# A change to a kernel

A Trainium2 kernel in Tile for eight cores. Each change is traced through the code before it is run; then its result is given, and at the end why.

## The inputs

From the reference program:

~~~python
D_MODEL = 1024
BATCH = 1
SEQ = 2048
DEPTH = 1
CHUNK = 64
N_META = 16
HEAD_DIM = 64
N_Q_HEADS = 16
N_KV_HEADS = 2
Q_PER_KV = N_Q_HEADS // N_KV_HEADS
ATTN_WIDTH = N_Q_HEADS * HEAD_DIM
KV_WIDTH = N_KV_HEADS * HEAD_DIM
WINDOW = 128
WINDOW_CHUNKS = WINDOW // CHUNK
ROT_DIM = HEAD_DIM // 4
ROPE_THETA = 500000.0
POOL_WINDOWS = (2, 4, 8, 16)
N_POOL_GROUPS = len(POOL_WINDOWS)
POOL_WIDTH = D_MODEL
POOL_GROUP_DIM = POOL_WIDTH // N_POOL_GROUPS
MIX_WIDTH = ATTN_WIDTH + POOL_WIDTH
SPLIT_SIZES = (ATTN_WIDTH, KV_WIDTH, KV_WIDTH, ATTN_WIDTH, POOL_WIDTH, POOL_WIDTH)
IN_WIDTH = sum(SPLIT_SIZES)
SPLIT_POINTS = tuple(int(s) for s in np.cumsum(SPLIT_SIZES)[:-1])
EPS = 1e-6
NEG_INF = -1e30
kernel_name = "hymba_swa_sink_pool_hybrid"
_drawn_inputs = setup_float32
def setup_float32(seed: int = 0) -> dict:
    key = jax.random.key(0)
    ks = jax.random.split(key, 9)
    f32 = jnp.float32
    x = jax.random.normal(ks[0], (BATCH, SEQ, D_MODEL), f32)
    meta_tokens = jax.random.normal(ks[1], (N_META, D_MODEL), f32)
    norm_gain = 1.0 + 0.02 * jax.random.normal(ks[2], (DEPTH, D_MODEL), f32)
    w_in = jax.random.normal(ks[3], (DEPTH, D_MODEL, IN_WIDTH), f32) * (D_MODEL ** -0.5)
    attn_sinks = jax.random.normal(ks[4], (DEPTH, N_Q_HEADS), f32)
    w_pool = jax.random.normal(ks[5], (DEPTH, N_POOL_GROUPS, POOL_GROUP_DIM, POOL_GROUP_DIM), f32) * (POOL_GROUP_DIM ** -0.5)
    pool_scale = 1.0 + 0.1 * jax.random.normal(ks[6], (DEPTH, POOL_WIDTH), f32)
    w_out = jax.random.normal(ks[7], (DEPTH, MIX_WIDTH, D_MODEL), f32) * (MIX_WIDTH ** -0.5)
    final_norm_gain = 1.0 + 0.02 * jax.random.normal(ks[8], (D_MODEL,), f32)
    return {"x": x, "meta_tokens": meta_tokens, "norm_gain": norm_gain, "w_in": w_in,
            "attn_sinks": attn_sinks, "w_pool": w_pool, "pool_scale": pool_scale,
            "w_out": w_out, "final_norm_gain": final_norm_gain}
def setup_float32(seed=0):
    import zlib
    import numpy as np
    out = dict(_drawn_inputs(seed))
    spreads = {}
    factors = {'meta_tokens': 2.77, 'norm_gain': 5.472, 'attn_sinks': 8.0, 'final_norm_gain': 2.996}
    for name, (base, spread) in spreads.items():
        noise = np.random.default_rng([zlib.crc32(name.encode()), seed]).standard_normal(out[name].shape)
        drawn = base * np.exp(spread * noise) if base else spread * noise
        out[name] = jnp.asarray(drawn.astype(out[name].dtype))
    for name, factor in factors.items():
        out[name] = (out[name] * factor).astype(out[name].dtype)
    return out
def setup_inputs():
    return {k: jnp.asarray(v).astype(jnp.bfloat16) for k, v in setup_float32(0).items()}
~~~

## The kernel

This version passes the check below.

~~~python
import numpy as np
import ml_dtypes
from concourse import mybir, bass
from concourse.libnrt import PhysicalAddress
import concourse.libnrt as libnrt
BF = mybir.dt.bfloat16
F32 = mybir.dt.float32
ALU = mybir.AluOpType
ACTF = mybir.ActivationFunctionType
AX = mybir.AxisListType
E = mybir.EngineType
EPS = 1e-6
NC_ = 352
KH, KQ, KM = 0, 64, 320
ZH, ZQ, ZM, ZN = 0, 64, 320, 384
NS = 128
def input_shard_spec():
    return {}
def core_table():
    half = 8
    inv = 500000.0 ** (-np.arange(half, dtype=np.float64) * (2.0 / 16))
    tab = np.zeros((8, 128, 2 * NC_ + 128), np.float32)
    perm = np.zeros((128, 128))
    for p in range(128):
        d = p % 64
        q = p + 8 if d < 8 else (p - 8 if d < 16 else p)
        perm[q, p] = 1.0
    tab[:, :, 2 * NC_:] = perm
    stab = np.zeros((8, 128, NS + 2), np.float32)
    for r in range(8):
        pos = np.zeros(NC_)
        pos[KQ:KM] = 16 + 256 * r + np.arange(256)
        pos[KH:KQ] = (16 + 256 * r - 64 + np.arange(64)) if r else np.arange(64) % 16
        pos[KM:KM + 16] = np.arange(16)
        ang = pos[None, :] * inv[:, None]
        C = np.ones((128, NC_))
        S = np.zeros((128, NC_))
        for kv in range(2):
            b = kv * 64
            C[b:b + 8] = np.cos(ang)
            C[b + 8:b + 16] = np.cos(ang)
            S[b:b + 8] = -np.sin(ang)
            S[b + 8:b + 16] = np.sin(ang)
        tab[r, :, 0:NC_] = C
        tab[r, :, NC_:2 * NC_] = S
        sel = np.zeros((128, NS))
        for j in range(64):
            sel[j if r else 64 + j % 16, j] = 1.0
        for j in range(16):
            for w in range(2):
                sel[64 + j, 64 + 32 * w + j] = 1.0
        stab[r, :, 0:NS] = sel
        stab[r, :, NS + 1] = 1.0
        if r == 0:
            stab[r, 0:64, NS] = -1e30
            stab[r, 0:64, NS + 1] = -3.0
    return tab.astype(ml_dtypes.bfloat16), stab.astype(ml_dtypes.bfloat16)
CW = {}
def const_table():
    parts = []
    off = 0
    def add(name, arr):
        nonlocal off
        CW[name] = (off, arr.shape[1])
        off += arr.shape[1]
        parts.append(arr)
    p = np.arange(128)
    selm = np.zeros((128, 32))
    selm[:, 0:16] = 1.0
    add("selm", selm)
    mask8 = np.zeros((128, 8, 64))
    for pp in range(128):
        mask8[pp, pp % 8, :] = 1.0
    add("mask8", mask8.reshape(128, 512))
    for n in (64, 32):
        add(f"fold{n}", (p[:, None] % n == p[None, :n]).astype(np.float32))
    return np.concatenate(parts, axis=1).astype(ml_dtypes.bfloat16)
def target_of(arm, r0=0):
    return PhysicalAddress.from_phys(
        libnrt.logical_to_physical_core_id(arm.logical - arm.logical % 8 + r0, arm.node_id_4), node_id=arm.node_id_4
    )
def arrivals(arm):
    tot = 0
    for r in range(1, 8):
        a = target_of(arm, r)
        tot += bin(libnrt.get_dma_mask_from_physical(a.phys, arm.pa.phys)).count("1")
    return tot
def kernel(tc, ins, outs):
    nc = tc.nc
    out = outs[0]
    ctab = const_table()
    ptab, stab = core_table()
    cdram = nc.inline_tensor(ctab, name="const_tab")
    sdram = nc.inline_tensor(stab, name="sel_tab")
    pdram = nc.inline_tensor(ptab, name="core_tab")
    from contextlib import ExitStack
    with ExitStack() as st:
        sb = st.enter_context(tc.sbuf_pool(name="sb", bufs=1))
        wk = st.enter_context(tc.sbuf_pool(name="wk", bufs=2))
        psum = st.enter_context(tc.psum_pool(name="psum", bufs=4))
        psuml = st.enter_context(tc.psum_pool(name="psuml", bufs=4))
        def T(shape, dt, name, tag=None):
            return sb.tile(shape, dt, name=name, tag=tag) if tag else sb.tile(shape, dt, name=name)
        def PS(name, shape=(128, 512), dt=F32):
            return psum.tile(list(shape), dt, name=name, tag="ps")
        def PL(name, shape=(128, 512), dt=F32):
            return psuml.tile(list(shape), dt, name=name, tag="pl")
        st.enter_context(tc.manual_schedule(engines={E.PE, E.DVE, E.Activation, E.Pool}))
        x = ins["x"]
        win, wout, wpool = ins["w_in"], ins["w_out"], ins["w_pool"]
        pid = nc.sync.partition_id()
        xt = [T([128, 1024], BF, "xt0"), T([128, 1024], BF, "xt1"), T([128, 1024], BF, "xt2")]
        NCA = 0
        cst = T([128, ctab.shape[1]], BF, "cst")
        ident = T([128, 128], BF, "ident")
        ones = T([128, 128], BF, "ones")
        nc.vector.memset(ones[:], 1.0)
        pt = T([128, ptab.shape[2]], BF, "pt")
        st_ = T([128, stab.shape[2]], BF, "st_")
        def C(name):
            o, n = CW[name]
            return cst[:, o:o + n]
        def wcols(t, o, name, c0, n, eng=None, k0=0, k1=8):
            (eng or nc.sync).dma_start(out=t[:, k0:k1, o:o + n], in_=win[0, 128 * k0:128 * k1, c0:c0 + n].rearrange("(k p) n -> p k n", p=128))
        def wslab(name, c0, n):
            t = T([128, 8, n], BF, name, tag=name + "_")
            wcols(t, 0, name, c0, n)
            return t
        wq = [T([128, 8, 512], BF, f"wq{i}", tag=f"wq{i}_") for i in range(2)]
        wcols(wq[0], 0, "wq0", 0, 256, nc.scalar, 0, 5)
        nc.sync.dma_start(out=xt[0][:], in_=x[0, bass.ds(pid * 256, 128), :])
        gna = T([8, 128], BF, "gna")
        gps = T([8, 128], BF, "gps")
        nc.gpsimd.dma_start(out=gna[:], in_=ins["norm_gain"][0, :].rearrange("(k p) -> k p", p=128))
        nc.gpsimd.affine_select(out=ident[:], in_=ones[:], pattern=[[-1, 128]], compare_op=ALU.is_equal, fill=0.0, base=0, channel_multiplier=1)
        ident = ident[:]
        nc.sync.dma_start(out=xt[1][:], in_=x[0, bass.ds(pid * 256 + 128, 128), :])
        wcols(wq[0], 0, "wq0", 0, 256, None, 5, 8)
        nc.gpsimd.dma_start(out=xt[2][64:80, :], in_=ins["meta_tokens"][:, :])
        nc.sync.dma_start(out=st_[:], in_=sdram[bass.ds(pid, 1), :, :].rearrange("o p f -> (o p) f"))
        nc.sync.dma_start(out=xt[2][0:64, :], in_=x[0, bass.ds((pid * 256 + 1984) % 2048, 64), :])
        nc.gpsimd.dma_start(out=gps[:], in_=ins["pool_scale"][0, :].rearrange("(k p) -> k p", p=128))
        wkv = wslab("wkv", 1024, 256)
        wcols(wq[0], 256, "wq0", 256, 256)
        nc.sync.dma_start(out=pt[:], in_=pdram[bass.ds(pid, 1), :, :].rearrange("o p f -> (o p) f"))
        wcols(wq[1], 0, "wq1", 512, 512)
        sk = T([128, 16], BF, "sk")
        nc.sync.dma_start(out=sk[:], in_=ins["attn_sinks"][0, :].partition_broadcast(128))
        wu = [wslab("wu0", 2304, 512), wslab("wu1", 2816, 512)]
        nc.sync.dma_start(out=cst[:, NCA:], in_=cdram[:, NCA:])
        wg = [wslab("wg0", 1280, 512), wslab("wg1", 1792, 512)]
        wgp = [wslab("wgp0", 3328, 512), wslab("wgp1", 3840, 512)]
        wp = T([128, 4, 2, 256], BF, "wp")
        nc.sync.dma_start(out=wp[:], in_=wpool[0].rearrange("g (k p) d -> p g k d", p=128))
        woa = T([128, 8, 1024], BF, "woa")
        wor = wout[0]
        nc.sync.dma_start(out=woa[:], in_=wor[0:1024, :].rearrange("(k p) n -> p k n", p=128))
        wop = [T([128, 4, 1024], BF, "wop0"), T([128, 4, 1024], BF, "wop1")]
        for hh in range(2):
            nc.sync.dma_start(out=wop[hh][:], in_=wor[1024 + 512 * hh:1536 + 512 * hh, :].rearrange("(k p) n -> p k n", p=128))
        PIECES = [(0, 64), (64, 32), (96, 32), (128, 32), (160, 32), (192, 32), (224, 32)]
        xs, fgs = [], {}
        for i, (r0, n) in enumerate(PIECES):
            w = 1024 * n // 128
            xs.append(T([128, w], BF, f"xs{i}"))
            for g in range(128 // n):
                nc.sync.dma_start(out=xs[i][n * g:n * g + n, :], in_=x[0, bass.ds(pid * 256 + r0, n), w * g:w * g + w])
        for n in (64, 32):
            w = 1024 * n // 128
            fgs[n] = T([128, w], BF, f"fgs{n}")
            for g in range(128 // n):
                nc.sync.dma_start(out=fgs[n][n * g:n * g + n, :], in_=ins["final_norm_gain"][w * g:w * g + w].partition_broadcast(n))
        wz = T([128, 512], BF, "wz")
        nc.vector.memset(wz[:], 0.0)
        pwarm = PS("pwarm")
        def warm(n):
            for _ in range(n):
                nc.tensor.matmul(pwarm[:], wz[:, 0:128], wz[:], start=True, stop=True)
        warm(7)
        epst = T([128, 1], F32, "epst")
        nc.vector.memset(epst[:], EPS)
        mhalf = T([128, 1], F32, "mhalf")
        nc.vector.memset(mhalf[:], -0.5)
        zT = T([128, 8, ZN], BF, "zT", tag="zg")
        zN = T([128, 8, 272], BF, "zN")
        ss = T([128, 4], F32, "ss")
        sb2 = T([128, 4], F32, "sb2")
        rs = T([128, 4], F32, "rs")
        rsv = T([128, 4], F32, "rsv")
        nc.gpsimd.memset(rsv[:], 0.0)
        junk = T([128, 512], BF, "junk")
        junkv = T([128, 512], BF, "junkv")
        gains = T([128, 16], F32, "gains")
        selw = st_[0:80, 0:NS]
        def stats(t):
            n = 80 if t == 2 else 128
            nc.scalar.activation(junk[0:n, 0:512], xt[t][0:n, 0:512], ACTF.Square, scale=1.0 / 32, accum_out=ss[0:n, t:t + 1])
            nc.vector.scalar_tensor_tensor(junkv[0:n, 0:512], xt[t][0:n, 512:1024], 1.0 / 1024, xt[t][0:n, 512:1024], ALU.mult, ALU.mult, accum_out=sb2[0:n, t:t + 1])
        def rms(t):
            n = 80 if t == 2 else 128
            nc.vector.scalar_tensor_tensor(ss[0:n, t:t + 1], ss[0:n, t:t + 1], EPS, sb2[0:n, t:t + 1], ALU.add, ALU.add)
            nc.gpsimd.tensor_tensor(rs[0:n, t:t + 1], ss[0:n, t:t + 1], mhalf[0:n, :], ALU.pow)
        dhl = {}
        def diag(t):
            n = 80 if t == 2 else 128
            base = selw if t == 2 else ident
            dh = T([128, 128], BF, f"dh{t}")
            dl = T([128, 128], BF, f"dl{t}")
            nc.vector.tensor_scalar(dh[0:n, :], base, rs[0:n, t:t + 1], None, ALU.mult)
            nc.vector.scalar_tensor_tensor(dl[0:n, :], base, rs[0:n, t:t + 1], dh[0:n, :], ALU.mult, ALU.subtract)
            dhl[t] = (dh, dl)
        def flip(t):
            pf = PL if t else PS
            banks = [pf("pza", (128, 5, 128), BF) if t < 2 else pf("pza", (128, 4, 128)), pf("pzb", (128, 4, 128), BF if t < 2 else F32)]
            ka = 5 if t < 2 else 4
            for k in range(8):
                o = banks[0][:, k, :] if k < ka else banks[1][:, k - ka, :]
                xk = xt[t][0:80 if t == 2 else 128, k * 128:k * 128 + 128]
                if t == 2:
                    nc.tensor.matmul(o, xk, selw, start=True, stop=True)
                else:
                    nc.tensor.transpose(o, xk, ident)
            return banks, ka
        def dest(t, k0, k1):
            if t == 2:
                return zT[:, k0:k1, :].rearrange("p k (b c) -> p k b c", c=64)[:, :, 0:6:5, :]
            return zT[:, k0:k1, ZQ + t * 128:ZQ + t * 128 + 128]
        def evac(t, f):
            banks, ka = f
            ga = gains[:, 0:ka].unsqueeze(2)
            src = banks[0][:]
            if t == 2:
                ga = ga.unsqueeze(3).to_broadcast([128, ka, 2, 64])
                src = src.rearrange("p k (b c) -> p k b c", c=64)
            else:
                ga = ga.to_broadcast([128, ka, 128])
            nc.vector.tensor_tensor(dest(t, 0, ka), src, ga, ALU.mult)
            for k in range(ka, 8):
                src = banks[1][:, k - ka, :]
                if t == 2:
                    src = src.rearrange("p (b c) -> p b c", c=64)
                nc.scalar.mul(dest(t, k, k + 1).squeeze(1), src, gains[:, k:k + 1])
        stats(0)
        g16 = PL("g16", (128, 8), BF)
        nc.tensor.transpose(g16[:, 0:8], gna[:], ident[0:8, 0:8])
        nc.vector.tensor_copy(gains[:, 0:8], g16[:, 0:8])
        f0 = flip(0)
        evac(0, f0)
        rms(0)
        f1 = flip(1)
        evac(1, f1)
        stats(1)
        rms(1)
        diag(0)
        qT = T([128, 8, 256], BF, "qT")
        qst = {}
        def proj_q(ip, mid=None):
            pq = (PL if ip == 1 else PS)("pq", (128, 2, 256))
            for s in range(2):
                if s and mid:
                    mid()
                m = 2 * ip + s
                for k in range(8):
                    nc.tensor.matmul(pq[:, s, :], wq[m // 4][:, k, (m % 4) * 128:(m % 4) * 128 + 128], zT[:, k, ZQ:ZM], start=k == 0, stop=k == 7)
            qst[ip] = pq
        pq = PS("pq", (128, 2, 256))
        for c0 in (0, 128):
            for m in range(2):
                for k in range(8):
                    nc.tensor.matmul(pq[:, m, c0:c0 + 128], wq[0][:, k, m * 128:m * 128 + 128], zT[:, k, ZQ + c0:ZQ + c0 + 128], start=k == 0, stop=k == 7)
        qst[0] = pq
        f2 = flip(2)
        stats(2)
        evac(2, f2)
        rms(2)
        diag(1)
        diag(2)
        Ct, St = pt[:, 0:NC_], pt[:, NC_:2 * NC_]
        V = T([128, 5, 128], BF, "V")
        VC = T([128, 128], BF, "VC")
        pv = PS("pv", (128, 3, 128))
        def v_window(w):
            for k in range(8):
                nc.tensor.matmul(pv[:, w, :], zT[:, k, 128 * w:128 * w + 128], wkv[:, k, 128:256], start=k == 0, stop=k == 7)
        pk = PS("pk", (128, NC_))
        def k_cols(c0, n):
            for k in range(8):
                nc.tensor.matmul(pk[:, c0:c0 + n], wkv[:, k, 0:128], zT[:, k, c0:c0 + n], start=k == 0, stop=k == 7)
        v_window(1)
        k_cols(KQ, 256)
        proj_q(1)
        pR = PL("pR", (128, ZN))
        R = T([128, ZN], F32, "R")
        for t in (0, 1):
            for i, d in enumerate(dhl[t]):
                nc.tensor.matmul(pR[:, ZQ + 128 * t:ZQ + 128 * t + 128], ones, d[:], start=i == 0, stop=i == 1)
        for c0, z0 in ((0, ZH), (64, ZM)):
            for i, d in enumerate(dhl[2]):
                nc.tensor.matmul(pR[:, z0:z0 + 64], ones[0:80, :], d[0:80, c0:c0 + 64], start=i == 0, stop=i == 1)
        nc.scalar.copy(R[:], pR[:])
        v_window(0)
        v_window(2)
        for c0, n in ((KH, 64), (KM, 32)):
            k_cols(c0, n)
        kraw = T([128, NC_], BF, "kraw")
        nc.gpsimd.tensor_copy(rsv[0:64, 0:1], rs[0:64, 2:3])
        nc.gpsimd.tensor_copy(rsv[64:128, 0:1], rs[0:64, 0:1])
        nc.gpsimd.tensor_copy(rsv[0:64, 1:2], rs[64:128, 0:1])
        nc.gpsimd.tensor_copy(rsv[64:128, 1:2], rs[0:64, 1:2])
        nc.gpsimd.tensor_copy(rsv[0:64, 2:3], rs[64:128, 1:2])
        nc.gpsimd.tensor_copy(rsv[64:80, 2:3], rs[64:80, 2:3])
        nc.gpsimd.tensor_copy(rsv[96:112, 2:3], rs[64:80, 2:3])
        for w, dst in ((0, V[:, 0, :]), (1, V[:, 2, :]), (2, VC[:])):
            nc.scalar.mul(dst, pv[:, w, :], rsv[:, w:w + 1])
        def z_norm(kk):
            nc.gpsimd.tensor_tensor(zN[:, kk:kk + 2, :], zT[:, kk:kk + 2, ZQ - 16:ZM], R[:, ZQ - 16:ZM].unsqueeze(1).to_broadcast([128, 2, 272]), ALU.mult)
        kt1 = T([128, NC_], BF, "kt1")
        def k_raw():
            nc.vector.tensor_tensor(kraw[:], pk[:], R[:, 0:NC_], ALU.mult)
            nc.gpsimd.tensor_tensor(kt1[:], kraw[:], Ct, ALU.mult)
        def v_shift():
            nc.scalar.copy(V[0:64, 1, :], V[64:128, 0, :])
            nc.scalar.copy(V[64:128, 1, :], V[0:64, 2, :])
            nc.scalar.copy(V[0:64, 3, :], V[64:128, 2, :])
            nc.scalar.copy(V[64:128, 3, :], VC[0:64, :])
            nc.scalar.copy(V[64:128, 4, :], VC[64:128, :])
            nc.scalar.copy(V[0:64, 4, :], VC[64:128, :])
        kd = T([128, 2, NC_], BF, "kd")
        def rot_k():
            pk2 = PL("pk2", (128, NC_))
            nc.tensor.matmul(pk2[:], pt[:, 2 * NC_:], kraw[:], start=True, stop=True)
            kt2 = T([128, NC_], BF, "kt2")
            nc.vector.tensor_tensor(kt2[:], pk2[:], St, ALU.mult)
            for kv in range(2):
                b = 64 * kv
                nc.vector.tensor_tensor(kd[b:b + 64, kv, :], kt1[b:b + 64, :], kt2[b:b + 64, :], ALU.add)
            nc.scalar.copy(kd[64:128, 0, :], kd[0:64, 0, :])
            nc.scalar.copy(kd[0:64, 1, :], kd[64:128, 1, :])
        nM = T([128, 4, 32], BF, "nM")
        nc.gpsimd.memset(nM[:], 0.0)
        skn = T([128, 2, 2, 2, 4], F32, "skn")
        for hp in range(2):
            for cp in range(2):
                nc.gpsimd.tensor_scalar(skn[:, :, hp, cp, :], sk[:, hp::2].rearrange("p (a b) -> p a b", a=2), -1.0, None, ALU.mult)
        Cq = Ct[:, KQ:KM].unsqueeze(1).to_broadcast([128, 2, 256])
        Sq = St[:, KQ:KM].unsqueeze(1).to_broadcast([128, 2, 256])
        def raw_q(ip):
            pq = qst[ip]
            qraw = wk.tile([128, 2, 256], BF, name="qraw")
            nc.vector.tensor_tensor(qraw[:], pq[:], R[:, ZQ:ZM].unsqueeze(1).to_broadcast([128, 2, 256]), ALU.mult)
            qst[ip] = qraw
        def cos_q(ip):
            qraw = qst[ip]
            q1 = wk.tile([128, 2, 544], BF, name="q1", tag="f0")[:, :, 0:256]
            (nc.vector if ip < 2 else nc.gpsimd).tensor_tensor(q1, qraw[:], Cq, ALU.mult)
            qst[ip] = (qraw, q1)
        def perm_q(ip):
            pq2 = (PS if ip == 3 else PL)("pq2", (128, 2, 256))
            qraw = qst[ip][0] if type(qst[ip]) is tuple else qst[ip]
            nc.tensor.matmul(pq2[:], pt[:, 2 * NC_:], qraw[:], start=True, stop=True)
            qp[ip] = pq2
        def rot_q(ip):
            q2 = wk.tile([128, 2, 544], BF, name="q2", tag="f1")[:, :, 0:256]
            nc.vector.tensor_tensor(q2, qp[ip][:], Sq, ALU.mult)
            nc.vector.tensor_tensor(qT[:, 2 * ip:2 * ip + 2, :], qst[ip][1], q2, ALU.add)
        def perm_rot_q(ip):
            perm_q(ip)
            rot_q(ip)
        qp = {}
        z_norm(0)
        k_raw()
        raw_q(0)
        cos_q(0)
        raw_q(1)
        cos_q(1)
        def mid2():
            rot_k()
            perm_rot_q(0)
        proj_q(2, mid=mid2)
        z_norm(2)
        z_norm(4)
        z_norm(6)
        perm_q(1)
        raw_q(2)
        rot_q(1)
        cos_q(2)
        v_shift()
        proj_q(3)
        perm_q(2)
        raw_q(3)
        rot_q(2)
        cos_q(3)
        pooled = T([128, 8, 256], BF, "pooled")
        def u_group(g, mid=None):
            u = wk.tile([128, 2, 272], BF, name="u")
            for s in range(2):
                m = 2 * g + s
                pu = PS("pu", (128, 272))
                for k in range(8):
                    nc.tensor.matmul(pu[:], wu[m // 4][:, k, (m % 4) * 128:(m % 4) * 128 + 128], zN[:, k, :], start=k == 0, stop=k == 7)
                if g == 0:
                    nc.scalar.copy(u[:, s, :], pu[:])
                else:
                    nc.vector.tensor_copy(u[:, s, :], pu[:])
                if s == 0 and mid:
                    mid()
            po = pooled[:, 2 * g:2 * g + 2, :]
            if g == 0:
                nc.gpsimd.tensor_tensor(po, u[:, :, 15:271], u[:, :, 16:272], ALU.subtract)
                return
            cur, lo = u, 0
            for lev in range(g + 1):
                sh = 1 << lev
                nxt = wk.tile([128, 2, 272], F32, name=f"w{lev}", tag=f"f{lev % 2}")
                lo2 = lo + sh
                nc.gpsimd.tensor_tensor(nxt[:, :, lo2:272], cur[:, :, lo2:272], cur[:, :, lo2 - sh:272 - sh], ALU.add)
                cur, lo = nxt, lo2
            def finish():
                nc.vector.scalar_tensor_tensor(po, u[:, :, 16:272], -float(2 << g), cur[:, :, 16:272], ALU.mult, ALU.add)
            return finish
        mask8 = C("mask8").rearrange("p (a b) -> p a b", a=8)
        HS = [128, 2, 2, 2, 4]
        Mm, Mt, MS, nb, Lw, Lm, es = [T(HS, F32, n) for n in ("Mm", "Mt", "MS", "nb", "Lw", "Lm", "es")]
        dm = T([128, 2, 2, 8, 16], F32, "dm")
        je = T([128, 128], BF, "je")
        def meta_max(kv):
            psm = [PS("psm", (128, 2, 4, 16)) for _ in range(2)]
            for mm in range(4):
                for cp in range(2):
                    for par in range(2):
                        c = 2 * cp + par
                        for hp in range(2):
                            b = 64 * hp
                            nc.tensor.matmul(psm[hp][64 * par:64 * par + 64, cp, mm, :], qT[b:b + 64, 4 * kv + mm, 64 * c:64 * c + 64], kd[b:b + 64, kv, KM:KM + 16], start=True, stop=True)
            for hp in range(2):
                if kv == 0:
                    nc.scalar.copy(dm[:, kv, hp], psm[hp][:].rearrange("p a b c -> p (a b) c"))
                else:
                    nc.vector.tensor_copy(dm[:, kv, hp], psm[hp][:].rearrange("p a b c -> p (a b) c"))
                nc.vector.tensor_reduce(Mt[:, kv, hp], dm[:, kv, hp], AX.X, ALU.max)
            nc.vector.scalar_tensor_tensor(MS[:, kv], Mt[:, kv], -0.125, skn[:, kv], ALU.mult, ALU.min)
        def row_scores(kv, cp):
            ps_ = [PL("psr", (128, 4, 128)) for _ in range(2)]
            for mm in range(4):
                m = kv * 4 + mm
                for par in range(2):
                    c = 2 * cp + par
                    for hp in range(2):
                        b = 64 * hp
                        nc.tensor.matmul(ps_[hp][64 * par:64 * par + 64, mm, :], qT[b:b + 64, m, 64 * c:64 * c + 64], kd[b:b + 64, kv, KH + 64 * c:KH + 64 * c + 128], start=True, stop=True)
            for hp in range(2):
                nc.vector.tensor_reduce(Mm[:, kv, hp, cp], ps_[hp][:], AX.X, ALU.max)
                nc.vector.scalar_tensor_tensor(nb[:, kv, hp, cp], Mm[:, kv, hp, cp], -0.125, MS[:, kv, hp, cp], ALU.mult, ALU.min)
            def row_exp():
                for hp in range(2):
                    for mm in range(4):
                        nc.scalar.activation(je[:], ps_[hp][:, mm, :], ACTF.Exp, bias=nb[:, kv, hp, cp, mm:mm + 1], scale=0.125, accum_out=Lw[:, kv, hp, cp, mm:mm + 1])
            return row_exp
        def meta_d(kv):
            for hp in range(2):
                nc.vector.scalar_tensor_tensor(dm[:, kv, hp], dm[:, kv, hp], 0.125, nb[:, kv, hp].rearrange("p a b -> p (a b)").unsqueeze(2).to_broadcast([128, 8, 16]), ALU.mult, ALU.add)
        u_group(0)
        meta_max(0)
        row_scores(0, 0)()
        row_scores(0, 1)()
        u1 = u_group(1, mid=lambda: perm_rot_q(3))
        meta_d(0)
        u2 = u_group(2)
        meta_max(1)
        row_scores(1, 0)()
        u1()
        u3 = u_group(3)
        last_rows = row_scores(1, 1)
        meta_d(1)
        g16b = PS("g16b", (128, 8), BF)
        nc.tensor.transpose(g16b[:], gps[:], ident[0:8, 0:8])
        for g in range(4):
            nc.vector.tensor_scalar(gains[:, 8 + 2 * g:10 + 2 * g], g16b[:, 2 * g:2 * g + 2], 0.5 / (2 << g), None, ALU.mult)
        biasm = T([128, 1], F32, "biasm")
        nc.vector.tensor_copy(biasm[:], st_[:, NS:NS + 1])
        cm = T([128, 1], F32, "cm")
        nc.vector.tensor_copy(cm[:], st_[:, NS + 1:NS + 2])
        nc.scalar.activation(dm[:], dm[:], ACTF.Exp)
        nc.vector.tensor_tensor(es[:], nb[:], skn[:], ALU.subtract)
        nc.scalar.activation(es[:], es[:], ACTF.Exp)
        last_rows()
        nc.vector.tensor_reduce(Lm[:].rearrange("p a b c d -> p (a b c d)"), dm[:].rearrange("p a b c d -> p (a b c) d"), AX.X, ALU.add)
        c0 = [t[:].rearrange("p a b c d -> p (a b) c d")[:, :, 0, :] for t in (Lw, Lm)]
        c1 = [t[:].rearrange("p a b c d -> p (a b) c d")[:, :, 1, :] for t in (Lw, Lm)]
        nc.vector.scalar_tensor_tensor(c0[0], c0[1], cm[:], c0[0], ALU.mult, ALU.add)
        nc.vector.tensor_tensor(c1[0], c1[1], c1[0], ALU.add)
        nc.vector.tensor_tensor(Lw[:], Lw[:], es[:], ALU.add)
        nc.scalar.activation(Lw[:], Lw[:], ACTF.Ln, scale=2.0)
        nc.vector.tensor_tensor(nb[:], nb[:], Lw[:], ALU.subtract)
        for kv in range(2):
            nbj = nb[:, kv].rearrange("p a b c -> p (a b) c")
            nc.vector.tensor_scalar(nM[:, :, 4 * kv:4 * kv + 4], nbj, 8.0, None, ALU.mult)
            nc.vector.scalar_tensor_tensor(nM[:, :, 8 + 4 * kv:12 + 4 * kv], nbj, 8.0, nM[:, :, 4 * kv:4 * kv + 4], ALU.mult, ALU.subtract)
        gate = T([128, 16, 256], BF, "gate")
        last_th = [None]
        def gate_pair(m0):
            pg = PS("pg", (128, 2, 256))
            for s in range(2):
                m = m0 + s
                w = (wg if m < 8 else wgp)[(m % 8) // 4]
                for k in range(8):
                    nc.tensor.matmul(pg[:, s, :], w[:, k, (m % 4) * 128:(m % 4) * 128 + 128], zN[:, k, 16:272], start=k == 0, stop=k == 7)
            th = wk.tile([128, 2, 256], BF, name="th", tag="th")
            last_th[0] = th
            nc.scalar.activation(th[:], pg[:], ACTF.Tanh, scale=0.5)
            nc.vector.scalar_tensor_tensor(gate[:, m0:m0 + 2, :], th[:], 1.0, pg[:], ALU.add, ALU.mult)
        gate_pair(0)
        gate_pair(2)
        gate_pair(4)
        gate_pair(6)
        pnm = PL("pnm", (128, 128), BF)
        nc.tensor.transpose(pnm[:], nM[:].rearrange("p a b -> p (a b)"), ident)
        bd = [T([128, 8, 64], BF, f"bd{par}") for par in range(2)]
        for par in range(2):
            nc.vector.tensor_tensor(bd[par][:], pnm[:, par * 64:par * 64 + 64].unsqueeze(1).to_broadcast([128, 8, 64]), mask8, ALU.mult)
        PT = T([128, 4, 2, 8, 64], BF, "PT")
        PTm = T([128, 2, 8, 64], BF, "PTm")
        selm = C("selm")
        def key_scores(par):
            pst = {}
            for cp in range(2):
                for kv in range(2):
                    for hp in range(2):
                        c = 2 * cp + par
                        b = 64 * hp
                        if kv == 0:
                            pst[cp, hp] = PL("pst", (128, 8, 64))
                        nc.tensor.matmul(pst[cp, hp][:, 4 * kv:4 * kv + 4, :], kd[b:b + 64, kv, KH + 64 * c:KH + 64 * c + 128], qT[b:b + 64, 4 * kv:4 * kv + 4, 64 * c:64 * c + 64], start=kv == 0, stop=False, skip_group_check=True)
            for cp in range(2):
                for hp in range(2):
                    j = 2 * hp + cp
                    nc.tensor.matmul(pst[cp, hp][:], ones[32 * j:32 * j + 32, :], bd[par][32 * j:32 * j + 32, :, :], start=False, stop=True, skip_group_check=True)
            for cp in range(2):
                for hp in range(2):
                    c = 2 * cp + par
                    bias = biasm[:] if c == 0 else 0.0
                    nc.scalar.activation(PT[:, c, hp, :, :], pst[cp, hp][:], ACTF.Exp, bias=bias, scale=0.125)
        def meta_scores():
            pstm = [PL("pstm", (128, 8, 64)) for _ in range(2)]
            for kv in range(2):
                for c in range(4):
                    for hp in range(2):
                        b = 64 * hp
                        nc.tensor.matmul(pstm[hp][32 * c:32 * c + 32, 4 * kv:4 * kv + 4, :], kd[b:b + 64, kv, KM:KM + 32], qT[b:b + 64, 4 * kv:4 * kv + 4, 64 * c:64 * c + 64], start=kv == 0, stop=False, skip_group_check=True)
            for c in range(4):
                for hp in range(2):
                    j = 2 * hp + c // 2
                    nc.tensor.matmul(pstm[hp][32 * c:32 * c + 32, :, :], selm[32 * j:32 * j + 32, :], bd[c % 2][32 * j:32 * j + 32, :, :], start=False, stop=True, skip_group_check=True)
            for hp in range(2):
                nc.scalar.activation(PTm[:, hp, :, :], pstm[hp][:], ACTF.Exp, scale=0.125)
        gate_pair(8)
        key_scores(0)
        u2()
        gate_pair(10)
        key_scores(1)
        u3()
        meta_scores()
        gate_pair(12)
        gated = T([128, 16, 256], BF, "gated", tag="zg")
        def values(cs):
            po = {c: PL("po", (128, 8, 64)) for c in cs}
            for c in cs:
                for kv in range(2):
                    for hp in range(2):
                        nc.tensor.matmul(po[c][64 * hp:64 * hp + 64, 4 * kv:4 * kv + 4, :], V[:, c, 64 * kv:64 * kv + 64], PT[:, c, hp, 4 * kv:4 * kv + 4, :], start=kv == 0, stop=False, skip_group_check=True)
            for kv in range(2):
                for hp in range(2):
                    for c in cs:
                        nc.tensor.matmul(po[c][64 * hp:64 * hp + 64, 4 * kv:4 * kv + 4, :], V[32 * c:32 * c + 32, 4, 64 * kv:64 * kv + 64], PTm[32 * c:32 * c + 32, hp, 4 * kv:4 * kv + 4, :], start=False, stop=kv == 1, skip_group_check=True)
            for c in cs:
                nc.vector.tensor_tensor(gated[:, 0:8, 64 * c:64 * c + 64], po[c][:], gate[:, 0:8, 64 * c:64 * c + 64], ALU.mult)
        def pool_mix(g):
            pm = PS("pm", (128, 2, 256))
            for dh in range(2):
                for k in range(2):
                    nc.tensor.matmul(pm[:, dh, :], wp[:, g, k, dh * 128:dh * 128 + 128], pooled[:, 2 * g + k, :], start=k == 0, stop=k == 1)
            for dh in range(2):
                m = 2 * g + dh
                if g < 2:
                    ms = wk.tile([128, 2, 272], F32, name="ms", tag=f"f{dh}")[:, 0, 0:256]
                    nc.scalar.mul(ms, pm[:, dh, :], gains[:, 8 + m:9 + m])
                    nc.gpsimd.tensor_tensor(gated[:, 8 + m, :], ms, gate[:, 8 + m, :], ALU.mult)
                    continue
                nc.vector.scalar_tensor_tensor(gated[:, 8 + m, :], pm[:, dh, :], gains[:, 8 + m:9 + m], gate[:, 8 + m, :], ALU.mult, ALU.mult)
        values((0, 1))
        pool_mix(0)
        pool_mix(1)
        gate_pair(14)
        values((2, 3))
        pool_mix(2)
        pool_mix(3)
        sqd = T([128, 1], F32, "sqd")
        nc.scalar.activation(sqd[:], last_th[0][:, 0, 0:1], ACTF.Sqrt, bias=epst[:], scale=0.0)
        def wo(k):
            return woa[:, k, :] if k < 8 else wop[(k - 8) // 4][:, (k - 8) % 4, :]
        fold = {}
        for n in (64, 32):
            fold[n] = T([128, n], F32, f"fold{n}")
            nc.vector.tensor_copy(fold[n][:], C(f"fold{n}"))
        lnd = [T([128, 8, 512], BF, "land0", tag="wq0_")[:]]
        for tag in ("wq1_", "wu0_", "wu1_"):
            lp = T([128, 2, 8, 256], BF, "landp_" + tag, tag=tag)
            lnd += [lp[:, 0], lp[:, 1]]
        def post_a(i, pp):
            r0, n = PIECES[i]
            w = 8 * n
            hi = wk.tile([128, w], F32, name=f"hi{n}")
            si = wk.tile([128, 1], F32, name="si")
            if i == len(PIECES) - 1:
                hi = pp
            else:
                nc.vector.tensor_tensor(hi[:], pp[:], xs[i][:], ALU.add)
            nc.scalar.activation(junkv[:, 0:w], hi[:], ACTF.Square, scale=1.0 / 32, accum_out=si[:])
            if i == len(PIECES) - 1:
                nc.vector.tensor_tensor(hf[:], pp[:], fgs[n][:], ALU.mult)
            return hi, si
        def post_b(i, hi, si):
            n = PIECES[i][1]
            psi = PS("psi", (128, 1))
            for g in range(128 // n):
                nc.tensor.matmul(psi[n * g:n * g + n, :], fold[n][:, 0:n], si[:], start=True, stop=True)
            rj = wk.tile([128, 1], F32, name="rj")
            ri = wk.tile([128, 1], F32, name="ri")
            nc.scalar.activation(ri[:], psi[:], ACTF.Sqrt, bias=epst[:])
            nc.vector.reciprocal(rj[:], ri[:])
            if i == len(PIECES) - 1:
                nc.vector.tensor_scalar(lnd[i][:, 0, :], hf[:], rj[:], None, ALU.mult)
            else:
                nc.vector.scalar_tensor_tensor(lnd[i][:, 0, :], hi[:], rj[:], fgs[n][:], ALU.mult, ALU.mult)
        hf = T([128, 256], F32, "hf")
        prev = None
        for i, (r0, n) in enumerate(PIECES):
            w = 8 * n
            pp = PS("pp", (128, w))
            last = i == len(PIECES) - 1
            if last:
                for g in range(128 // n):
                    nc.tensor.matmul(pp[n * g:n * g + n, :], ident[:, r0 - 128:r0 - 128 + n], xt[1][:, g * w:g * w + w], start=True, stop=False, skip_group_check=True)
            for k in range(16):
                if prev and k == 12:
                    post_b(*prev)
                for g in range(128 // n):
                    nc.tensor.matmul(pp[n * g:n * g + n, :], gated[:, k, r0:r0 + n], wo(k)[:, g * w:g * w + w], start=k == 0 and not last, stop=k == 15, skip_group_check=True)
            prev = (i,) + post_a(i, pp)
        post_b(*prev)
        out8 = out[0].rearrange("(s r) c -> r s c", s=8)
        allnd = [l[:, 1:8, :] for l in lnd]
        with tc.collective(replica_groups=[list(range(8))], shared_outs=allnd, sems=len(PIECES)) as cc:
            for i, (r0, n) in enumerate(PIECES):
                w = 8 * n
                for arm in tc.SwitchCoreId([E.Pool, E.SP], n=128):
                    r = arm.logical % 8
                    if r == 0:
                        if i == 0:
                            cc.wait_entry_barrier(synchronizes=allnd)
                        cc.wait_inc(cc.sems[i], arrivals(arm), acquire=[allnd[i]])
                        for g in range(128 // n):
                            (nc.sync if g < 2 else nc.gpsimd).dma_start(out=out8[r0:r0 + n, :, w * g:w * g + w], in_=lnd[i][n * g:n * g + n, :, :])
                    else:
                        tgt = target_of(arm)
                        cc.remote_dma(
                            lnd[i][:, r, :], lnd[i][:, 0, :], remote_sem=cc.sems[i], pid=tgt.pnc, routing_id=tgt.rid,
                            dma_engine_mask=libnrt.get_dma_mask_from_physical(arm.pa.phys, tgt.phys),
                        )
~~~

## The check

Each version is built for the chip and then run in the instruction-level simulator with its race detector on. The run must end, and the outputs must be finite and agree with the reference within bounds. A version can fail by a data race, a semaphore race, a deadlock, NaN or inf, wrong values, a read of memory that it has not written, or a refusal by the build. The simulator fills memory that was never written with NaN and refuses most reads of bytes that still belong to an earlier tile. Tile gives a tile its slot at its first write; tiles of one tag take their slots in the order in which the code first writes them, while other ready work may be reordered; a deadlock over slots is found when the kernel is built. The race detector takes semaphore waits and drains, with what follows from them, as order. Queue order serves between TensorE's matmuls and transposes, except in the row-tile case below; on another engine it does not order a compute instruction's write after an earlier compute instruction's read, whatever the distance. It also counts as data races, when nothing orders them, two engines on one PSUM bank and 32-partition quadrant, reads included; two matmuls from different row tiles of one tiling mode into one bank and quadrant; and two Pool instructions in which different Q7 cores both read or both write the same 16 partitions, the cores being counted from each operand's start partition. A wait on an engine's compute instruction covers its earlier compute instructions. Most reads of SBUF or PSUM bytes last written under another tensor's name are refused, padding included.

## Change 1, to the kernel above

~~~diff
--- before.py
+++ after.py
@@ -342,6 +342,10 @@
         for hp in range(2):
             for cp in range(2):
                 nc.gpsimd.tensor_scalar(skn[:, :, hp, cp, :], sk[:, hp::2].rearrange("p (a b) -> p a b", a=2), -1.0, None, ALU.mult)
+        biasm = T([128, 1], F32, "biasm")
+        nc.gpsimd.tensor_copy(biasm[:], st_[:, NS:NS + 1])
+        cm = T([128, 1], F32, "cm")
+        nc.gpsimd.tensor_copy(cm[:], st_[:, NS + 1:NS + 2])
         Cq = Ct[:, KQ:KM].unsqueeze(1).to_broadcast([128, 2, 256])
         Sq = St[:, KQ:KM].unsqueeze(1).to_broadcast([128, 2, 256])
         def raw_q(ip):
@@ -363,9 +367,6 @@
             q2 = wk.tile([128, 2, 544], BF, name="q2", tag="f1")[:, :, 0:256]
             nc.vector.tensor_tensor(q2, qp[ip][:], Sq, ALU.mult)
             nc.vector.tensor_tensor(qT[:, 2 * ip:2 * ip + 2, :], qst[ip][1], q2, ALU.add)
-        def perm_rot_q(ip):
-            perm_q(ip)
-            rot_q(ip)
         qp = {}
         z_norm(0)
         k_raw()
@@ -375,35 +376,37 @@
         cos_q(1)
         def mid2():
             rot_k()
-            perm_rot_q(0)
+            perm_q(0)
         proj_q(2, mid=mid2)
         z_norm(2)
         z_norm(4)
         z_norm(6)
         perm_q(1)
         raw_q(2)
+        rot_q(0)
         rot_q(1)
         cos_q(2)
         v_shift()
         proj_q(3)
         perm_q(2)
         raw_q(3)
-        rot_q(2)
         cos_q(3)
         pooled = T([128, 8, 256], BF, "pooled")
-        def u_group(g, mid=None):
-            u = wk.tile([128, 2, 272], BF, name="u")
-            for s in range(2):
-                m = 2 * g + s
-                pu = PS("pu", (128, 272))
-                for k in range(8):
-                    nc.tensor.matmul(pu[:], wu[m // 4][:, k, (m % 4) * 128:(m % 4) * 128 + 128], zN[:, k, :], start=k == 0, stop=k == 7)
-                if g == 0:
-                    nc.scalar.copy(u[:, s, :], pu[:])
-                else:
-                    nc.vector.tensor_copy(u[:, s, :], pu[:])
-                if s == 0 and mid:
-                    mid()
+        us = {}
+        def u_half(g, s):
+            if s == 0:
+                us[g] = wk.tile([128, 2, 272], BF, name="u")
+            u = us[g]
+            m = 2 * g + s
+            pu = PS("pu", (128, 272))
+            for k in range(8):
+                nc.tensor.matmul(pu[:], wu[m // 4][:, k, (m % 4) * 128:(m % 4) * 128 + 128], zN[:, k, :], start=k == 0, stop=k == 7)
+            if m == 0:
+                nc.scalar.copy(u[:, s, :], pu[:])
+            else:
+                nc.vector.tensor_copy(u[:, s, :], pu[:])
+        def u_pool(g):
+            u = us[g]
             po = pooled[:, 2 * g:2 * g + 2, :]
             if g == 0:
                 nc.gpsimd.tensor_tensor(po, u[:, :, 15:271], u[:, :, 16:272], ALU.subtract)
@@ -418,6 +421,22 @@
             def finish():
                 nc.vector.scalar_tensor_tensor(po, u[:, :, 16:272], -float(2 << g), cur[:, :, 16:272], ALU.mult, ALU.add)
             return finish
+        gate = T([128, 16, 256], BF, "gate")
+        last_th = [None]
+        th_pool = st.enter_context(tc.sbuf_pool(name="thp", bufs=3))
+        def gate_pair(m0):
+            pg = PS("pg", (128, 2, 256))
+            for s in range(2):
+                m = m0 + s
+                w = (wg if m < 8 else wgp)[(m % 8) // 4]
+                for k in range(8):
+                    nc.tensor.matmul(pg[:, s, :], w[:, k, (m % 4) * 128:(m % 4) * 128 + 128], zN[:, k, 16:272], start=k == 0, stop=k == 7)
+            th = th_pool.tile([128, 2, 256], BF, name="th", tag="th")
+            last_th[0] = th
+            nc.scalar.activation(th[:], pg[:], ACTF.Tanh, scale=0.5)
+            def gate_out():
+                nc.vector.scalar_tensor_tensor(gate[:, m0:m0 + 2, :], th[:], 1.0, pg[:], ALU.add, ALU.mult)
+            return gate_out
         mask8 = C("mask8").rearrange("p (a b) -> p a b", a=8)
         HS = [128, 2, 2, 2, 4]
         Mm, Mt, MS, nb, Lw, Lm, es = [T(HS, F32, n) for n in ("Mm", "Mt", "MS", "nb", "Lw", "Lm", "es")]
@@ -459,29 +478,33 @@
         def meta_d(kv):
             for hp in range(2):
                 nc.vector.scalar_tensor_tensor(dm[:, kv, hp], dm[:, kv, hp], 0.125, nb[:, kv, hp].rearrange("p a b -> p (a b)").unsqueeze(2).to_broadcast([128, 8, 16]), ALU.mult, ALU.add)
-        u_group(0)
+        u_half(0, 0)
         meta_max(0)
         row_scores(0, 0)()
         row_scores(0, 1)()
-        u1 = u_group(1, mid=lambda: perm_rot_q(3))
+        u_half(0, 1)
+        u_pool(0)
+        rot_q(2)
+        u_half(1, 0)
+        perm_q(3)
+        rot_q(3)
+        u_half(1, 1)
         meta_d(0)
-        u2 = u_group(2)
+        u1 = u_pool(1)
+        u_half(2, 0)
+        u_half(2, 1)
         meta_max(1)
         row_scores(1, 0)()
-        u1()
-        u3 = u_group(3)
+        u2 = u_pool(2)
+        u_half(3, 0)
+        u_half(3, 1)
         last_rows = row_scores(1, 1)
         meta_d(1)
-        g16b = PS("g16b", (128, 8), BF)
-        nc.tensor.transpose(g16b[:], gps[:], ident[0:8, 0:8])
-        for g in range(4):
-            nc.vector.tensor_scalar(gains[:, 8 + 2 * g:10 + 2 * g], g16b[:, 2 * g:2 * g + 2], 0.5 / (2 << g), None, ALU.mult)
-        biasm = T([128, 1], F32, "biasm")
-        nc.vector.tensor_copy(biasm[:], st_[:, NS:NS + 1])
-        cm = T([128, 1], F32, "cm")
-        nc.vector.tensor_copy(cm[:], st_[:, NS + 1:NS + 2])
+        nc.vector.tensor_tensor(es[:], nb[:], skn[:], ALU.subtract)
+        u1()
+        u3 = u_pool(3)
+        gate_pair(0)()
         nc.scalar.activation(dm[:], dm[:], ACTF.Exp)
-        nc.vector.tensor_tensor(es[:], nb[:], skn[:], ALU.subtract)
         nc.scalar.activation(es[:], es[:], ACTF.Exp)
         last_rows()
         nc.vector.tensor_reduce(Lm[:].rearrange("p a b c d -> p (a b c d)"), dm[:].rearrange("p a b c d -> p (a b c) d"), AX.X, ALU.add)
@@ -496,28 +519,14 @@
             nbj = nb[:, kv].rearrange("p a b c -> p (a b) c")
             nc.vector.tensor_scalar(nM[:, :, 4 * kv:4 * kv + 4], nbj, 8.0, None, ALU.mult)
             nc.vector.scalar_tensor_tensor(nM[:, :, 8 + 4 * kv:12 + 4 * kv], nbj, 8.0, nM[:, :, 4 * kv:4 * kv + 4], ALU.mult, ALU.subtract)
-        gate = T([128, 16, 256], BF, "gate")
-        last_th = [None]
-        def gate_pair(m0):
-            pg = PS("pg", (128, 2, 256))
-            for s in range(2):
-                m = m0 + s
-                w = (wg if m < 8 else wgp)[(m % 8) // 4]
-                for k in range(8):
-                    nc.tensor.matmul(pg[:, s, :], w[:, k, (m % 4) * 128:(m % 4) * 128 + 128], zN[:, k, 16:272], start=k == 0, stop=k == 7)
-            th = wk.tile([128, 2, 256], BF, name="th", tag="th")
-            last_th[0] = th
-            nc.scalar.activation(th[:], pg[:], ACTF.Tanh, scale=0.5)
-            nc.vector.scalar_tensor_tensor(gate[:, m0:m0 + 2, :], th[:], 1.0, pg[:], ALU.add, ALU.mult)
-        gate_pair(0)
-        gate_pair(2)
-        gate_pair(4)
-        gate_pair(6)
+        late = [gate_pair(m) for m in (2, 4, 6)]
         pnm = PL("pnm", (128, 128), BF)
         nc.tensor.transpose(pnm[:], nM[:].rearrange("p a b -> p (a b)"), ident)
         bd = [T([128, 8, 64], BF, f"bd{par}") for par in range(2)]
         for par in range(2):
             nc.vector.tensor_tensor(bd[par][:], pnm[:, par * 64:par * 64 + 64].unsqueeze(1).to_broadcast([128, 8, 64]), mask8, ALU.mult)
+        for f in late:
+            f()
         PT = T([128, 4, 2, 8, 64], BF, "PT")
         PTm = T([128, 2, 8, 64], BF, "PTm")
         selm = C("selm")
@@ -553,14 +562,18 @@
                     nc.tensor.matmul(pstm[hp][32 * c:32 * c + 32, :, :], selm[32 * j:32 * j + 32, :], bd[c % 2][32 * j:32 * j + 32, :, :], start=False, stop=True, skip_group_check=True)
             for hp in range(2):
                 nc.scalar.activation(PTm[:, hp, :, :], pstm[hp][:], ACTF.Exp, scale=0.125)
-        gate_pair(8)
+        gate_pair(8)()
         key_scores(0)
         u2()
-        gate_pair(10)
+        gate_pair(10)()
         key_scores(1)
         u3()
+        g16b = PS("g16b", (128, 8), BF)
+        nc.tensor.transpose(g16b[:], gps[:], ident[0:8, 0:8])
+        for g in range(4):
+            nc.vector.tensor_scalar(gains[:, 8 + 2 * g:10 + 2 * g], g16b[:, 2 * g:2 * g + 2], 0.5 / (2 << g), None, ALU.mult)
         meta_scores()
-        gate_pair(12)
+        gate_pair(12)()
         gated = T([128, 16, 256], BF, "gated", tag="zg")
         def values(cs):
             po = {c: PL("po", (128, 8, 64)) for c in cs}
@@ -590,7 +603,7 @@
         values((0, 1))
         pool_mix(0)
         pool_mix(1)
-        gate_pair(14)
+        gate_pair(14)()
         values((2, 3))
         pool_mix(2)
         pool_mix(3)
~~~

### Trace

1. Hunks, in order.
 - `biasm` and `cm` move up and are filled by `nc.gpsimd.tensor_copy` from `st_`, [128,1], BF to F32.
 - `perm_rot_q` is deleted. `mid2` now calls only `perm_q(0)`; `rot_q(0)` moves after `raw_q(2)`, and `rot_q(2)` leaves this place. Tags touched: `pl`, `qraw`, `f0`, `f1`.
 - `u_group` is split into `u_half(g, s)` and `u_pool(g)` with a dict `us`. Tag `u` in `wk`, bufs=2, [128,2,272] BF.
 - `gate`, `last_th` and `gate_pair` move up; `gate_pair` returns a closure; `th` moves to a new pool `thp`, bufs=3.
 - The score sequence is reordered, with `rot_q(2)` and `rot_q(3)` in it; `u1()` moves after `u_half(3, 1)`; `es` is computed earlier; `gate_pair(0)()` precedes the `Exp` of `dm`.
 - `late` holds three gate pairs over the `bd` writes.
 - `g16b` and the scale of `gains[:, 8:16]` move after `u3()`; the remaining gate pairs become `gate_pair(m)()`.

2. `biasm` and `cm`. Operands are in SBUF on Pool, which is legal. `st_` is written by the DMA from `sdram`, over all 128 rows and NS+2 columns, before any read. The two Pool copies read different columns and write different tiles, both from partition 0, so each Q7 core keeps its own 16 partitions. Later readers are `bias = biasm[:]` and `cm[:]`, after the writes in code. Closed.

3. `perm_rot_q` removed. Its callers were `mid2` and the lambda handed to `u_group(1)`; both are gone from the diff. No dangling name.

4. Tag `qraw`, 2 slots. qraw0 and qraw1 fill it. `raw_q(2)` needs qraw0 released: its readers are `cos_q(0)` and `perm_q(0)`, both earlier. `raw_q(3)` needs qraw1: `cos_q(1)` and `perm_q(1)` are earlier. Closed.

5. Tag `f0`. Its first tiles are q1(0), q1(1), q1(2), q1(3). `cos_q(2)` runs on Pool and needs q1(0) released by the add in `rot_q(0)`, which now stands just before it. `cos_q(3)` needs q1(1), released by `rot_q(1)`. Does `rot_q(2)`, moved later, hold up anything? w0 of `u_pool(1)` needs q1(2); `rot_q(2)` and `rot_q(3)` both precede `u1 = u_pool(1)`. Tag `f1`: q2(0..3) are written and consumed inside each `rot_q`, so the next one finds slots. Closed for these.

6. Tag `pl`, 4 banks. Near the change the tiles are pza, pzb (flip 2), pq(1), pR, pk2, pq2(0), pq2(1), pq2(2), then psr pairs. pq2(2) is written by `perm_q(2)` and read by `rot_q(2)`, which now follows `row_scores(0, 1)`.
 - At `row_scores(0, 0)`: pk2 is done after kt2, pq2(0) after `rot_q(0)`, pq2(1) after `rot_q(1)`, and pq2(2) is still held. Two psr tiles fit.
 - At `row_scores(0, 1)`: held are pq2(2) and the first psr pair until its `row_exp` ends on ScalarE, which needs only earlier DVE work. If a slot comes from whichever is free, three banks suffice. If slots were taken strictly in rotation, the second psr tile would need pq2(2)'s bank, and its DVE reduce stands before `rot_q(2)`, which would be a cycle. The language text speaks of a free pool; the item stays open as only possible.

7. Tag `u`, 2 slots, by hand. `st.enter_context(tc.manual_schedule(engines={E.PE, E.DVE, E.Activation, E.Pool}))` keeps DVE in the written order, so a copy cannot be moved past a later DVE instruction. `T` calls `sb.tile(shape, dt, name=name)` with no tag for many different tiles in a bufs=1 pool, so a tile without a tag is keyed by its name; all four `us[g]` carry name "u".
 - u(0): first write is `nc.scalar.copy` in `u_half(0, 0)`, slot A. Its last reader is the Pool subtract in `u_pool(0)`.
 - u(1): first write is the DVE copy in `u_half(1, 0)`, slot B. Readers: the Pool add at lev 0 in `u_pool(1)`, and `finish()`, whose first input is `u[:, :, 16:272]`.
 - u(2): first write is the DVE copy in `u_half(2, 0)`; slot A is free once `u_pool(0)` has run. Readers: `u_pool(2)` and `u2()`.
 - u(3): first write is the DVE `tensor_copy` in `u_half(3, 0)`. It needs A or B.

8. Question: who has released A or B when `u_half(3, 0)` is reached? The new lines read `u2 = u_pool(2)`, `u_half(3, 0)`, `u_half(3, 1)`, `last_rows = row_scores(1, 1)`, `meta_d(1)`, the `es` subtract, `u1()`. Slot B is held by u(1) until `u1()`, a DVE instruction six items further on. Slot A is held by u(2) until `u2()`, after `key_scores(0)`. Both releases lie behind the very DVE copy that waits. In the old order `u1()` stood before `u_group(3)`, so B was freed first. Does the closure read another tile? `u_pool` sets `u = us[g]` and `finish` uses that local `u`, hence us[1]. The cycle is: the copy for u(3) waits for `u1()`, and `u1()` waits on DVE for the copy. Choice of slot does not help, since both are live.

9. w1(1) is held until `u1()`, and `u_pool(2)` runs before it: w1(2) takes the other `f1` slot, while w0(2) and w2(2) take `f0` slots after w0(1) is read. Fits. `u_pool(3)` follows `u1()` and has one free slot per step.

10. Gates. `late` holds three pg banks out of four and three `th` slots out of three. In the written order DVE has only the `bd` work between the matmuls and `f()`, and `pnm` is in the other pool. `gate_pair(0)()` has already emitted its DVE part, so its slots free. Space grows by one [128,2,256] BF buffer, 1 KiB per partition, in place of the two in `wk`; the growth is small.

11. `es` is read by its `Exp` after its DVE write, and `nb` and `skn` are complete after `row_scores(1, 1)`. `gains[:, 8:16]` is written before `pool_mix(0)` reads it. `g16b` is a PE transpose into a BF tile read by DVE, as an ordered dependency. Both closed.

12. Weighing. Step 8 is a certain cycle over the two slots of tag `u`, fixed by the written DVE order and independent of timing. Step 6 could add a second cycle of the same kind, only under rotation. No race, illegal operand or value fault was found that would come earlier. The forecast is that the build finds a deadlock when it tries to give u(3) its slot.

Verdict before the run: it deadlocks (chance of passing: 4 in 100).

### Result

The version deadlocked.

~~~text
concourse.bass_interp.DeadlockException: Deadlock detected!
Tile u_782 (needed by I-792, InstTensorCopy from kernel.py::407) is waiting for a slot of tag 'u' (without tag= or offset=, a tile's tag is its name) of pool 'wk' (bufs=2); all of that tag's slots are held by u_654, u_686.
Tile pg_896 (needed by I-897, InstMatmult from kernel.py::433) is waiting for a slot of tag 'ps' of pool 'psum' (bufs=4); all of that tag's slots are held by pg_837, pg_877, pu_783, pu_793.
If the tiles on a line above must be live at the same time, raise bufs= for their tag or give some of them another tag.
Core 0, ins I-802, InstTensorCopy from kernel.py::407 deadlocked waiting for instruction I-792, InstTensorCopy from kernel.py::407 to start in instruction I-802
Core 0, ins I-821, InstTensorReduce from kernel.py::471 deadlocked waiting for instruction I-802, InstTensorCopy from kernel.py::407 to start in instruction I-821
Core 0, ins I-822, InstTensorScalarPtr from kernel.py::472 deadlocked waiting for instruction I-821, InstTensorReduce from kernel.py::471 to complete in instruction I-822
Core 0, ins I-823, InstTensorReduce from kernel.py::471 deadlocked waiting for instruction I-822, InstTensorScalarPtr from kernel.py::472 to start in instruction I-823
Core 0, ins I-824, InstTensorScalarPtr from kernel.py::472 deadlocked waiting for instruction I-823, InstTensorReduce from kernel.py::471 to complete in instruction I-824
Core 0, ins I-825, InstTensorScalarPtr from kernel.py::480 deadlocked waiting for instruction I-822, InstTensorScalarPtr from kernel.py::472 to complete in instruction I-825
Core 0, ins I-825, InstTensorScalarPtr from kernel.py::480 deadlocked waiting for instruction I-824, InstTensorScalarPtr from kernel.py::472 to start in instruction I-825
Core 0, ins I-826, InstTensorScalarPtr from kernel.py::480 deadlocked waiting for instruction I-825, InstTensorScalarPtr from kernel.py::480 to start in instruction I-826
[cut]
~~~

## Trying a fix

Step 8 found this cycle. `u_782` is u(3); its copy I-792 needs a slot of tag 'u', both held by `u_654` and `u_686`, u(1) and u(2). The 'ps' line follows from it. `u1()` must precede `u_half(3, 0)`, which frees a slot without extra space.

~~~diff
--- before.py
+++ after.py
@@ -497,4 +497,5 @@
         row_scores(1, 0)()
         u2 = u_pool(2)
+        u1()
         u_half(3, 0)
         u_half(3, 1)
@@ -502,5 +503,4 @@
         meta_d(1)
         nc.vector.tensor_tensor(es[:], nb[:], skn[:], ALU.subtract)
-        u1()
         u3 = u_pool(3)
         gate_pair(0)()
~~~

`u1()` needs only u(1) and the Pool sums of `u_pool(1)`, all written earlier, so DVE reaches it and u(3) gets that slot. It also frees an `f1` slot before `u_pool(3)`. The three late gates fit their pools once the `pu` banks drain. What remains is the held pq2(2) bank of step 6, but the message lists slots as held by live tiles, which points to any free bank. A hidden race or another slot cycle is less likely than a pass. Chance of passing: 87 in 100.

The patched version passed the check.

The pass confirms that the cycle over tag `u` is gone and that it hid no second failure; the patched version was not run on a chip. The patch cures the fault. It gives up the later place of `u1()`, so the score reduces and the `es` subtract now stand behind it on DVE. "`u1()` must precede `u_half(3, 0)`" is stricter than the rule: `u2()` placed there would free the other slot, and with bufs=3 a third slot would fit u(3).

## Why change 1 failed

The case turns on the slot rule in the check: a tile takes its slot at its first write, and must wait there, while all slots of its tag are held, until one of those tiles is released. That is joined to the written order that `tc.manual_schedule` keeps on DVE, so a release behind the waiting write never comes. Before the change, `u1()` stood before `u_group(3)` and protected these lines.

On a chip. The build stops while the instructions are being ordered, so no program exists and nothing reaches a chip.

The trace in hindsight. Step 8 decided it, with step 7's hand count of the two slots.

Step 8 is false in one count, "six items further on". After `u_half(3, 0)` come `u_half(3, 1)`, `row_scores(1, 1)`, `meta_d(1)`, the `es` subtract, then `u1()`, the fifth. The cycle stands all the same. Step 1 is also false in a small point: `mid2` does not call only `perm_q(0)`, since it still calls `rot_k()` first; nothing in the verdict rests on it.

Step 6 left open whether the psr tiles could wait behind pq2(2) under strict rotation. The patched version keeps that order and passes, so there is no cycle there.

To carry over. When a reordering moves a closure that reads a rotating tile past the first write of a later tile of the same tag, count the live tiles against bufs at that write, and check whether every instruction that would release a slot stands behind it on an engine kept in written order, or waits for it through another engine.
